# A change to a kernel

A Trainium2 kernel in raw Bass. Each change is traced through the code before it is run; then its result is given, and at the end why.

## The inputs

From the reference program:

~~~python
D_MODEL = 1024
BATCH = 1
SEQ = 2048
DEPTH = 1
DEC_BATCH = 8
DEC_SEQ = 4
PAST_LEN = 8192
PAGE_SIZE = 128
HEAD_DIM = 64
MIX_WIDTH = D_MODEL
N_HEADS_SB = (MIX_WIDTH // HEAD_DIM) // 2
N_HEADS_DIL = MIX_WIDTH // HEAD_DIM - N_HEADS_SB
W_SB = N_HEADS_SB * HEAD_DIM
W_DIL = N_HEADS_DIL * HEAD_DIM
DILATIONS = ((128, 1), (512, 4), (2048, 16))
W_MAX = max(w for w, _ in DILATIONS)
ROT_DIM = HEAD_DIM // 4
ROPE_THETA = 500000.0
Q_BLOCK = 128
PLE_DIM = 256
SB_BIAS_INIT = -8.0
EPS = 1e-6
kernel_name = "hymba_stickbreak_dilated_decoder_step"
_drawn_inputs = setup_inputs
def setup_inputs(seed: int = 0) -> dict:
    key = jax.random.key(seed)
    ks = jax.random.split(key, 24)
    f32 = jnp.float32
    n_pages = PAST_LEN // PAGE_SIZE
    n_used = DEC_BATCH * n_pages
    n_phys = n_used + max(1, n_used // 4)
    n_buf = min(W_MAX, PAST_LEN)
    nrm = lambda k, shp, sc=1.0: jax.random.normal(k, shp, f32) * sc
    page_table = jax.random.permutation(ks[0], n_phys)[:n_used].reshape(DEC_BATCH, n_pages).astype(jnp.int32)
    return {
        "x_prompt": nrm(ks[1], (BATCH, SEQ, D_MODEL)),
        "x_sample": nrm(ks[2], (DEC_BATCH, DEC_SEQ, D_MODEL)),
        "cache_k_sb": nrm(ks[3], (DEPTH, n_phys, PAGE_SIZE, N_HEADS_SB, HEAD_DIM)),
        "cache_v_sb": nrm(ks[4], (DEPTH, n_phys, PAGE_SIZE, N_HEADS_SB, HEAD_DIM)),
        "cache_k_win": nrm(ks[5], (DEPTH, DEC_BATCH, n_buf, N_HEADS_DIL, HEAD_DIM)),
        "cache_v_win": nrm(ks[6], (DEPTH, DEC_BATCH, n_buf, N_HEADS_DIL, HEAD_DIM)),
        "page_table": page_table,
        "p_prompt": nrm(ks[7], (DEPTH, BATCH, SEQ, PLE_DIM)),
        "p_sample": nrm(ks[8], (DEPTH, DEC_BATCH, DEC_SEQ, PLE_DIM)),
        "attn_norm": 1.0 + nrm(ks[9], (DEPTH, D_MODEL), 0.02),
        "w_in": nrm(ks[10], (DEPTH, D_MODEL, 4 * MIX_WIDTH), D_MODEL ** -0.5),
        "sb_bias": SB_BIAS_INIT + nrm(ks[18], (DEPTH, N_HEADS_SB), 0.1),
        "q_norm_dil": 1.0 + nrm(ks[11], (DEPTH, HEAD_DIM), 0.02),
        "k_norm_dil": 1.0 + nrm(ks[12], (DEPTH, HEAD_DIM), 0.02),
        "out_norm_sb": 1.0 + nrm(ks[13], (DEPTH, W_SB), 0.02),
        "out_norm_dil": 1.0 + nrm(ks[14], (DEPTH, W_DIL), 0.02),
        "w_out": nrm(ks[15], (DEPTH, MIX_WIDTH, D_MODEL), MIX_WIDTH ** -0.5),
        "w_ple": nrm(ks[16], (DEPTH, PLE_DIM, D_MODEL), PLE_DIM ** -0.5),
        "w_ple_gate": nrm(ks[17], (DEPTH, D_MODEL, D_MODEL), D_MODEL ** -0.5),
    }
def setup_inputs(seed=0):
    import zlib
    import numpy as np
    out = dict(_drawn_inputs(seed))
    spreads = {}
    factors = {'attn_norm': 2.82,
     'q_norm_dil': 8.0,
     'k_norm_dil': 3.121,
     'out_norm_sb': 8.0,
     'out_norm_dil': 8.0}
    for name, (base, spread) in spreads.items():
        noise = np.random.default_rng([zlib.crc32(name.encode()), seed]).standard_normal(out[name].shape)
        drawn = base * np.exp(spread * noise) if base else spread * noise
        out[name] = __import__('jax').numpy.asarray(drawn.astype(out[name].dtype))
    for name, factor in factors.items():
        out[name] = (out[name] * factor).astype(out[name].dtype)
    return out
~~~

## The kernel

This version passes the check below. Parts that the changes do not touch are left out, as marked.

~~~python
import math
import concourse.bass as bass
from concourse import mybir
from contextlib import ExitStack
F32 = mybir.dt.float32
F32R = mybir.dt.float32r
I32 = mybir.dt.int32
ALU = mybir.AluOpType
ACT = mybir.ActivationFunctionType
AX = mybir.AxisListType
P = 128
D = 1024
SEQ = 2048
DEC_B, DEC_S = 8, 4
NS = DEC_B * DEC_S
H, DH = 8, 64
W = H * DH
PAIRS = H // 2
# ... lines 19 to 22 left out
TILES = SEQ // P
KC = D // P
# ... lines 25 to 28 left out
class Mem:
# ... lines 30 to 40 left out
    def sem(self, name):
        self.used.append(self.nc.alloc_semaphore(name=f"{self.tag}_{name}"))
        return self.used[-1]
    def sems(self, name, n):
        return [self.sem(f"{name}{i}") for i in range(n)]
# ... lines 46 to 48 left out
        engine=mybir.EngineType.Activation, ins=[], outs=[]))
def flat(ap):
    n = len(ap.shape)
    if n == 5:
        return ap.rearrange("a b s h d -> (a b s) (h d)")
    return ap
def hold(eng, sem, value):
    eng.wait_ge(sem, value)
    if not isinstance(value, int):
        eng.sem_inc(TICK[0], 1)
TICK = [None]
def steps(eng, body):
    for item in (0, 1, 2):
        body(item, item % 2, item // 2)
    with eng.Fori(1, TILES // 2 - 1) as o:
        body(1 + 2 * o, 1, o)
        body(2 + 2 * o, 0, o + 1)
    for item in (TILES - 1, TILES):
        body(item, item % 2, item // 2)
def following(item, slot, use):
    return item + 1, 1 - slot, use + slot
def first(item):
# ... lines 71 to 83 stand in the diff
    C0 = half * GROUPS * W
    C1 = GROUPS * W
    QK_STEPS = 6
    ctx = ExitStack()
    with ctx:
# ... lines 89 to 103 left out
        else:
            x_in = m.sb("x_in", [P, 2, D])
            junk = m.sb("junk", [P, D])
            ident = m.sb("ident", [P, P])
            ps_T = m.ps("ps_T", [P, 2, 512])
        ps_G = m.ps("ps_G", [P, GROUPS, 512])
        w_loaded = m.sems("w_loaded", 4)
        w_hi_done = m.sem("w_hi_done")
        w_split = m.sem("w_split")
        consts = m.sem("consts")
        norm_loaded = m.sem("norm_loaded")
        mhalf_set = m.sem("mhalf_set")
        x_loaded = m.sems("x_loaded", 2)
        grp_done = m.sem("grp_done")
        evacuated = m.sem("evacuated")
        stored = [m.sems(f"stored{g}_", 2) for g in range(GROUPS)]
# ... lines 120 to 156 left out
        def loaded(eng, c):
            if c < AHEAD:
                eng.wait_ge(ahead_loaded[c], 16)
            else:
                eng.wait_ge(w_loaded[c % 4], 16 * ((c - AHEAD) // 4 + 1))
        def kept(item, slot):
            n = rows_of(item)
            by_chunk = "p (c r) -> p c r"
            hi, lo, scale = t["xT_hi"][bass.ts(item, P), :], t["xT_lo"][bass.ts(item, P), :], t["x_scale"][bass.ts(item, P), :]
# ... lines 166 to 170 left out
        def _(sp):
# ... lines 172 to 174 left out
            if not mixer_b:
                sp.dma_start(ident[:, :], t["ident"][:, :]).then_inc(consts, 16)
# ... lines 177 to 186 left out
            if mixer_b:
                for i, n in enumerate(("q_norm_dil", "k_norm_dil")):
                    sp.dma_start(g_qk[:, i, :], t[n][0:1, :].to_broadcast([P, DH])).then_inc(consts, 16)
                sp.dma_start(rope[:, :, :], t["rope"].rearrange("n p r -> p n r")).then_inc(consts, 16)
            def load(item, slot):
                n = rows_of(item)
                sp.dma_start(x_in[0:n, slot, :], x_p[bass.ts(item - 1, P), :]).then_inc(x_loaded[slot], 16)
            def body(item, slot, use):
# ... lines 195 to 201 stand in the diff
                                .then_inc(ahead_loaded[c], 16)
                if not last(item) and mixer_b:
# ... lines 204 to 233 left out
        def _(pool):
            nc.gpsimd.memset(mhalf[:, :], -0.5).then_inc(mhalf_set, 1)
            hold(pool, mhalf_set, 1)
            def rms(item, slot, use):
# ... lines 238 to 242 left out
                nc.gpsimd.tensor_scalar(stat[0:n, slot, 1:2], stat[0:n, slot, 0:1], 1.0 / D, EPS,
                                        ALU.mult, ALU.add).then_inc(mean_done, 1)
# ... lines 245 to 271 left out
        def _(dve):
            dve.wait_ge(norm_loaded, 16)
            def split(c):
                k, cols = c // 2, slice((c % 2) * D, (c % 2 + 1) * D)
# ... lines 276 to 279 left out
            def low_parts(item, slot, use):
# ... lines 281 to 283 left out
                for b in range(2):
                    dve.wait_ge(hi_done, 2 * item + b + 1)
                    src = ps_T[:, b, :].rearrange("p (c r) -> p c r", r=P)[:, :, 0:n]
# ... lines 287 to 331 left out
        def _(act):
            load_exp_ln_table(nc, act)
            act.wait_ge(norm_loaded, 16)
            def high_w(c):
                k, cols = c // 2, slice((c % 2) * D, (c % 2 + 1) * D)
# ... lines 337 to 339 left out
            def high_parts(item, slot, use):
# ... lines 341 to 346 left out
                for b in range(2):
                    act.wait_ge(x_turned, 2 * item + b + 1)
                    src = ps_T[:, b, :].rearrange("p (c r) -> p c r", r=P)[:, :, 0:n]
                    nc.scalar.activation(xT_hi[:, slot, 4 * b:4 * b + 4, 0:n], src, ACT.Copy).then_inc(hi_done, 1)
            def body(item, slot, use):
# ... lines 352 to 356 left out
                for g in range(GROUPS):
# ... lines 358 to 361 left out
                    nc.scalar.activation(out[0:n, slot, g * W:(g + 1) * W], ps_G[0:n, g, :], ACT.Copy,
                                         scale=stat[0:n, slot, r:r + 1]).then_inc(evacuated, 1)
# ... lines 364 to 380 left out
        def _(pe):
            def turn(item, slot, use):
# ... lines 383 to 392 left out
            def body(item, slot, use):
# ... lines 394 to 398 left out
                if first(item):
                    for k in range(KC):
                        pe.wait_ge(w_split, 2 * k + 2)
                        for g in range(GROUPS):
                            cols = slice(g * W, (g + 1) * W)
# ... lines 404 to 414 left out
                for g in range(GROUPS):
                    if not first(item):
                        pe.wait_ge(evacuated, GROUPS * item - GROUPS + g + 1)
                    for k in range(KC):
                        cols = slice(g * W, (g + 1) * W)
# ... lines 420 to 426 left out
                    if g == 1 and not last(item) and not mixer_b:
                        turn(*following(item, slot, use))
            if not mixer_b:
                pe.wait_ge(consts, 16)
                turn(0, 0, 0)
            steps(pe, body)
def stick_breaking_prompt(nc, t, held, pair_loaded, dil_qk_loaded):
    QT = 512 // P
    NQ = TILES // QT
    STEPS = []
    for Q in range(NQ):
        for s in range(QT * Q + QT):
# ... lines 439 to 445 stand in the diff
        return (g // NP,) + STEPS[g % NP]
    def first_col(g):
        p, Q, j, s = step(g)
        return max(0, j - QT * Q) * P
    def diagonal(g):
        p, Q, j, s = step(g)
        return j >= QT * Q
    def scaled_to(g):
# ... lines 454 to 480 stand in the diff
        ident = m.sb("ident", [P, P])
        ident_r = m.sb("ident_r", [P, P], F32R)
# ... lines 483 to 494 left out
        qk_in = held[:, :].rearrange("p (a n d) -> p a n d", a=2, d=P)
        v_all = m.sb("v_all", [P, TILES, W])
        T_hi = m.sb("T_hi", [P, 2, 2, SEQ], F32R)
        T_lo = m.sb("T_lo", [P, 2, 2, SEQ], F32R)
        el = m.sb("el", [P, 2, 2, 512])
        sp_ = m.sb("sp", [P, 2, 2, 512])
# ... lines 501 to 503 left out
        E = m.sb("E", [P, 3, 512])
        LE = m.sb("LE", [P, 2, 512])
        acc = m.sb("acc", [P, 2, 512])
        o_out = m.sb("o_out", [P, 2, TILES, P])
# ... lines 508 to 518 stand in the diff
        z_done = m.sem("z_done")
        exp_done = m.sem("exp_done")
        ln_done = m.sem("ln_done")
# ... lines 522 to 527 left out
        a_done = m.sem("a_done")
        av_done = m.sem("av_done")
        L_read = m.sem("L_read")
        acc_done = m.sem("acc_done")
# ... lines 532 to 553 stand in the diff
            else:
# ... lines 555 to 575 stand in the diff
                sp.dma_start(o_rows[:, tiles, (PAIRS - 1) * P:PAIRS * P],
                             o_out[:, (PAIRS - 1) % 2, tiles, :]).then_inc(o_stored, 16)
            sp.wait_ge(o_stored, 16 * (PAIRS - 1 + NQ))
        @block.gpsimd
        def _(pool):
            nc.gpsimd.memset(zeros[:, :], 0.0).then_inc(zeroed, 1)
            nc.gpsimd.memset(lift[:, :], 0.0).then_inc(zeroed, 1)
            pool.wait_ge(zeroed, 2)
            for r in range(0, P, 32):
                nc.gpsimd.memset(lift[r:r + 1, :], 1.0).then_inc(zeroed, 1)
            def high(g):
                c, b = first_col(g), g % 2
                for h in range(2):
                    pool.wait_ge(sp_done, 2 * g + h + 1)
# ... lines 590 to 602 stand in the diff
            dve.wait_ge(zeroed, 6)
            nc.vector.tensor_copy(lift_r[:, :], lift[:, :]).then_inc(set_up, 1)
            nc.vector.tensor_scalar(later_r[:, :], suffix[:, 0, :], -NEG, None, ALU.mult).then_inc(set_up, 1)
            dve.wait_ge(set_up, 5)
            nc.vector.tensor_tensor(bias_lo[:, :], bias[:, :], bias_hi[:, :].bitcast(F32), ALU.subtract).then_inc(set_up, 1)
            dve.wait_ge(set_up, 6)
            for h in range(2):
                for n, part in enumerate((bias_hi, bias_lo)):
                    r = slice(h * DH + 32 * n, h * DH + 32 * n + 32)
                    nc.vector.tensor_copy(bias_at[r, :], part[r, h:H:2].bitcast(F32)).then_inc(set_up, 1)
            dve.wait_ge(set_up, 10)
            for h in range(2):
                nc.vector.tensor_copy(all_r[:, h, (1 - h) * DH:(2 - h) * DH], zeros[:, 0:DH]).then_inc(set_up, 1)
# ... lines 616 to 626 stand in the diff
                    dve.wait_ge(ln_done, g + 1)
                if g >= 2:
                    dve.wait_ge(lo_done, 2 * g + h - 3)
                nc.vector.scalar_tensor_tensor(out=sp_[:, b, h, c:512], in0=Z[:, z(g), h, c:512], scalar=LINEAR,
                                               in1=el[:, b, h, c:512], op0=ALU.max, op1=ALU.min).then_inc(sp_done, 1)
            def low(g, h):
                c, b = first_col(g), g % 2
                dve.wait_ge(hi_done, 2 * g + h + 1)
                nc.vector.tensor_tensor(sp_lo[:, b, h, c:512], sp_[:, b, h, c:512],
                                        sp_hi[:, b, h, c:512].bitcast(F32), ALU.subtract).then_inc(lo_done, 1)
            def scale(g):
                p, Q, j, s = step(g)
                c, c0 = first_col(g), 512 if s == 0 else first_col(g - 1)
                dve.wait_ge(av_done, g + 1)
                if s == 0 and NQ * p + Q >= 2:
                    dve.wait_ge(o_turned, NQ * p + Q - 1)
                if c < c0:
                    op = nc.vector.tensor_copy(acc[:, Q % 2, c:c0], L[:, c:c0])
                if c0 < 512:
                    dve.wait_ge(E_done, scaled_to(g))
                    op = nc.vector.tensor_tensor(LE[:, g % 2, c0:512], L[:, c0:512], E[:, g % 3, c0:512], ALU.mult)
                op.then_inc(L_read, 1)
            def add(g):
                p, Q, j, s = step(g)
                if s > 0:
                    c0 = first_col(g - 1)
                    dve.wait_ge(L_read, g + 1)
                    if scaled_to(g) > 1:
# ... lines 655 to 692 stand in the diff
                if g >= 2:
                    act.wait_ge(sp_done, 2 * g - 2)
                nc.scalar.activation(el[:, g % 2, :, c:512], Z[:, z(g), :, c:512], ACT.Exp).then_inc(exp_done, 1)
            def ln(g):
                c = first_col(g)
                act.wait_ge(exp_done, g + 1)
                nc.scalar.activation(el[:, g % 2, :, c:512], el[:, g % 2, :, c:512], ACT.Ln, bias=1.0).then_inc(ln_done, 1)
            def weights(g):
                c = first_col(g)
                act.wait_ge(sum_done, 2 * g + 2)
                if g >= 2:
                    act.wait_ge(av_done, g - 1)
                nc.scalar.activation(a[:, g % 2, :, c:512], Z[:, z(g), :, c:512], ACT.Exp).then_inc(a_done, 1)
            def left(g):
                c0 = first_col(g - 1)
                act.wait_ge(total_done, totals_to(g - 1))
# ... lines 709 to 750 stand in the diff
                    nc.tensor.matmul(Z[:, z(g), h, c:512], lift_r[r, :], bias_row[r, p, c:512], start=True, stop=False,
                                     skip_group_check=True)
                if diagonal(g):
                    for h in range(2):
                        nc.tensor.matmul(Z[:, z(g), h, c:c + P], ident_r[:, :], later_r[:, :], start=False, stop=False,
                                         skip_group_check=True)
                for n, (kt, qt) in enumerate(((T_hi, T_hi), (T_lo, T_hi), (T_hi, T_lo))):
                    for h in range(2):
                        r = slice(h * DH, (h + 1) * DH)
                        mm = nc.tensor.matmul(Z[:, z(g), h, c:512], kt[r, p % 2, 1, keys], qt[r, p % 2, 0, qs],
                                              start=False, stop=(n == 2), skip_group_check=True)
                        if n == 2:
                            mm.then_inc(z_done, 1)
            def sums(g):
                c, b = first_col(g), g % 2
                for h in range(2):
                    pe.wait_ge(hi_done, 2 * g + h + 1)
                    nc.tensor.matmul(Z[:, z(g), h, c:512], suf_r[:, :], sp_hi[:, b, h, c:512], start=False,
                                     stop=False, skip_group_check=True)
                for h in range(2):
                    pe.wait_ge(lo_done, 2 * g + h + 1)
                    nc.tensor.matmul(Z[:, z(g), h, c:512], suf_r[:, :], sp_lo[:, b, h, c:512], start=False,
                                          stop=True, skip_group_check=True).then_inc(sum_done, 1)
            def totals(g):
                c, b, (p, Q, j, s) = first_col(g), g % 2, step(g)
                if j == 0:
                    return
                if scaled_to(g) > 0:
                    pe.wait_ge(E_done, scaled_to(g))
                for n, part in enumerate((sp_hi, sp_lo)):
                    for h in range(2):
                        mm = nc.tensor.matmul(total[:, c:512], all_r[:, h, :], part[:, b, h, c:512],
                                              start=(s == 0 and n == 0 and h == 0), stop=(j == 1 and n == 1 and h == 1),
                                              skip_group_check=True)
                mm.then_inc(total_done, 1)
            def weigh(g):
                c, (p, Q, j, s) = first_col(g), step(g)
                if p == 0 and s == 0 and Q < 2:
                    pe.wait_ge(v_loaded[Q], 16)
                pe.wait_ge(a_done, g + 1)
                if g > 0:
                    pe.wait_ge(L_read, g)
                for h in range(2):
# ... lines 794 to 817 stand in the diff
        sp.dma_start(view[:, i, :, :], src.rearrange("(n p) c -> p n c", p=P)[:, :, p * P:(p + 1) * P]).then_inc(loaded, 16)
def paged_constants(held):
    C, views, at = H * DEC_S, {}, 0
    for name, rows, shape in (("ident", P, (P,)), ("own", P, (W,)), ("pick", P, (DEC_S,)), ("newer", P, (P,)),
# ... lines 822 to 824 left out
        view = held[0:rows, at:at + size]
        views[name] = view.rearrange("p (a b) -> p a b", a=shape[0]) if len(shape) == 2 else view
        at += size
    return views
def load_paged_constants(sp, t, held, loaded):
    v = paged_constants(held)
    sp.dma_start(v["qk_new"][:, 0, :], t["q_sb_s"]).then_inc(loaded, 16)
    sp.dma_start(v["qk_new"][:, 1, :], flat(t["k_sb_s"])).then_inc(loaded, 16)
    sp.dma_start(v["v_new"], flat(t["v_sb_s"])).then_inc(loaded, 16)
    for name, src in (("ident", "ident"), ("own", "own_head4"), ("pick", "pick4"), ("newer", "newer"), ("every", "every"),
                      ("spread", "spread"), ("fresh", "fresh")):
        sp.dma_start(v[name], t[src]).then_inc(loaded, 16)
    for c in range(P // DEC_S):
        h = c % H
        sp.dma_start(v["bias"][c * DEC_S:(c + 1) * DEC_S, :], t["sb_bias"][0:1, h:h + 1].to_broadcast([DEC_S, 1])) \
            .then_inc(loaded, 16)
def dilated_prompt(nc, t, held, dil_qk_loaded, paged_loaded):
    DILS = (1, 4, 16)
# ... lines 843 to 847 left out
    NI = len(ITEMS)
    G = NI * PAIRS
    FILLS = 8
    CLOSES = [br == 2 or x % 4 == 2 for br, x in ITEMS]
    GROUPS = sum(CLOSES)
# ... lines 853 to 880 left out
    with ctx:
        m = Mem(nc, ctx, "dil")
        ident = m.sb("ident", [P, P])
# ... lines 884 to 888 left out
        T_hi = m.sb("T_hi", [P, 2, 2, SEQ], F32R)
        T_lo = m.sb("T_lo", [P, 2, 2, SEQ], F32R)
# ... lines 891 to 896 left out
        o_out = m.sb("o_out", [P, 2, TILES, P])
        Z = m.ps("Z", [P, 4, 512])
        ps_T = m.ps("ps_T", [P, 2, 512])
        O = m.ps("O", [P, 512])
        OB = m.ps("OB", [P, 512])
        ident_loaded = m.sem("ident_loaded")
        masks_loaded = m.sem("masks_loaded")
        consts_r = m.sem("consts_r")
        v_loaded = m.sems("v_loaded", 2)
        qk_odd_loaded = m.sem("qk_odd_loaded")
        turned = m.sem("turned")
        turn_hi = m.sem("turn_hi")
        turn_lo = m.sem("turn_lo")
# ... lines 910 to 917 left out
        o_turned = m.sem("o_turned")
# ... lines 919 to 928 left out
        def _(sp):
            sp.dma_start(ident[:, :], t["ident"][:, :]).then_inc(ident_loaded, 16)
            def load_v(b):
                p, br = b // NB, b % NB
                cols, runs = slice(p * P, (p + 1) * P), TILES // DILS[br]
# ... lines 934 to 951 left out
        def _(pool):
            def store(b):
                p, br = b // NB, b % NB
                cols, runs = slice(p * P, (p + 1) * P), TILES // DILS[br]
# ... lines 956 to 971 left out
        def _(dve):
# ... lines 973 to 976 left out
            def low(p, f, src):
                dve.wait_ge(turn_hi, FILLS * p + f + 1)
                cols = slice((f % 4) * 512, (f % 4 + 1) * 512)
# ... lines 980 to 1005 left out
            def put_out(g):
                p, br, x = item(g)
                b, x4 = branch(g), x - x % 4
                dve.wait_ge(o_turned, group(g) + 1)
                dve.wait_ge(inv_done, group(g) + 1)
                if x4 == 0 and b >= 2:
                    dve.wait_ge(stored[b % 2], 2 * 16 * dmas_to(b - 2))
                nc.vector.tensor_tensor(o_out[:, b % 2, x4:x4 + 4, :].rearrange("p n (h d) -> p (n h) d", d=DH),
                                        OB[:, :].rearrange("p (n d) -> p n d", d=DH),
                                        inv[:, group(g) % 2, :, :].rearrange("p n h -> p (n h)").unsqueeze(2)
                                        .to_broadcast([P, 8, DH]), ALU.mult).then_inc(o_scaled, 1)
                if ends(g):
                    dve.wait_ge(ln_done, b + 1)
                    nc.vector.tensor_tensor(lse[:, b % 2, :, :], lse[:, b % 2, :, :], keep[:, b % 2, 0, :, :],
                                            ALU.subtract).then_inc(lse_done, 1)
# ... lines 1021 to 1035 left out
        def _(act):
            load_exp_ln_table(nc, act)
            def high(p, f, src):
                act.wait_ge(turned, FILLS * p + f + 1)
                nc.scalar.activation(T_hi[:, p % 2, f // 4, (f % 4) * 512:(f % 4 + 1) * 512], src, ACT.Copy).then_inc(turn_hi, 1)
# ... lines 1041 to 1045 left out
            def weights(g):
                p, br, x = item(g)
                b, nt = branch(g), count(g)
                w = 512 // nt
                for h in range(2):
                    act.wait_ge(max_done, 2 * g + h + 1)
                    if g >= 2:
                        act.wait_ge(pt_done[h], g - 1)
                    for n in range(nt):
                        cols = slice(n * w, (n + 1) * w)
                        e = nc.scalar.activation(sc[:, g % 2, h, cols], Z[:, 2 * (g % 2) + h, cols], ACT.Exp,
                                                 bias=keep[:, b % 2, 0, x + n, h:h + 1],
                                                 accum_out=keep[:, b % 2, 1, x + n, h:h + 1])
                    e.then_inc(exp_done, 1)
# ... lines 1060 to 1134 left out
            def turn_out(g):
                pe.wait_ge(oT_copied, group(g) + 1)
                for n in range(4):
                    tr = nc.tensor.transpose(OB[:, n * P:(n + 1) * P], oT[:, n * P:(n + 1) * P], ident[:, :])
                tr.then_inc(o_turned, 1)
# ... lines 1140 to 1168 left out
def stick_breaking_sample(nc, t, held, paged_loaded):
    C = H * DEC_S
    NC = 4
    GP = 4
# ... lines 1173 to 1176 left out
    RING = 2 * NC
    LANES = PAGE // GP
    GROUPS = PAGES // GP
    TB = 4
    ctx = ExitStack()
    with ctx:
        m = Mem(nc, ctx, "sbs")
        views = paged_constants(held)
        ident, own, pick, newer, every, spread, bias, fresh, qk_new, v_new = (
            views[n] for n in ("ident", "own", "pick", "newer", "every", "spread", "bias", "fresh", "qk_new", "v_new"))
        every_table = m.sb("every_table", [P, DEC_B * PAGES], I32)
        page_f = m.sb("page_f", [P, DEC_B * GROUPS])
        rows = m.sb("rows", [P, DEC_B * GROUPS], I32)
# ... lines 1190 to 1203 left out
        sp_ = m.sb("sp", [P, CK])
        S = m.sb("S", [P, CK])
# ... lines 1206 to 1212 left out
        Z = m.ps("Z", [P, 512])
        AT = m.ps("AT", [P, 512])
# ... lines 1215 to 1227 left out
        k_loaded = m.sems("k_loaded", RING)
        v_loaded = m.sems("v_loaded", RING)
# ... lines 1230 to 1242 left out
        a_done = m.sem("a_done")
# ... lines 1244 to 1419 left out
            def weights(n):
                act.wait_ge(arg_done, n + 1)
                nc.scalar.activation(a[:, :], a[:, :], ACT.Exp).then_inc(a_done, 1)
# ... lines 1423 to 1500 left out
            def weigh(n):
                b, s = n // NSB, n % NSB
                for j in range(NC):
                    q = NC * n + j
                    pe.wait_ge(v_loaded[q % RING], 16 * (q // RING + 1))
                pe.wait_ge(aT_copied, n + 1)
                if s == 0:
                    if b > 0:
                        pe.wait_ge(o_masked, b)
                    nc.tensor.matmul(O[0:C, :], aT_new[:, b, :], v_new[:, :], start=True, stop=False)
                for i in range(GP):
                    for j in range(NC):
                        mm = nc.tensor.matmul(O[j * C:(j + 1) * C, :], aT[:, i, j * C:(j + 1) * C], v_ring[:, (NC * n + j) % RING, i, :],
                                              start=(s == 0 and i == 0 and j > 0), stop=(s == NSB - 1 and i == GP - 1))
                mm.then_inc(av_done, 1)
# ... lines 1516 to 1553 left out
def dilated_sample(nc, t):
    C = H * DEC_S
    E = 4
    STEPS = DEC_B // E
    NA = 512 // P
# ... lines 1559 to 1561 left out
    with ctx:
        m = Mem(nc, ctx, "dls")
        ident = m.sb("ident", [P, P])
# ... lines 1565 to 1584 left out
        F = m.ps("F", [P, 512])
        O = m.ps("O", [P, 512])
        R = m.ps("R", [P, 512])
        consts = m.sem("consts")
# ... lines 1589 to 1593 left out
        k_loaded = m.sems("k_loaded", E)
        v_loaded = m.sems("v_loaded", 2)
        v_new_loaded = m.sem("v_new_loaded")
        turned = m.sem("turned")
# ... lines 1598 to 1676 left out
            def weights(st):
                dve.wait_ge(consts, 16 * 4)
                dve.wait_ge(scored, 2 * st + 2)
                if st > 0:
                    dve.wait_ge(p_turned, st)
                nc.vector.tensor_tensor(s[:, 0:1024], Sc[:, :, :].rearrange("p a c -> p (a c)"), mask[:, 0:1024], ALU.add)
                nc.vector.tensor_tensor(s[:, 1024:KEYS], F[:, 0:DEC_S], mask[:, 1024:KEYS], ALU.add).then_inc(masked, 1)
                dve.wait_ge(masked, st + 1)
                nc.vector.tensor_reduce(stat[:, st, 0:1], s[:, :], AX.X, ALU.max, negate=True).then_inc(max_done, 1)
                dve.wait_ge(exp_done, st + 1)
                nc.vector.tensor_tensor(s[:, :], s[:, :], count[:, :], ALU.mult).then_inc(counted, 1)
                dve.wait_ge(counted, st + 1)
                nc.vector.tensor_reduce(stat[:, st, 1:2], s[:, :], AX.X, ALU.add).then_inc(summed, 1)
                dve.wait_ge(summed, st + 1)
                nc.vector.reciprocal(stat[:, st, 2:3], stat[:, st, 1:2]).then_inc(inv_done, 1)
                dve.wait_ge(p_turned, st + 1)
                nc.vector.tensor_copy(pT[:, NA:NT, :], ps_T[:, 1, :].rearrange("p (n c) -> p n c", c=P)).then_inc(p_copied[1], 1)
# ... lines 1694 to 1795 left out
def merge(nc, t):
    PC = PLE // P
    N = TILES + 1
    ctx = ExitStack()
    with ctx:
# ... lines 1801 to 1821 left out
        ident = m.sb("ident", [P, P])
        T = m.ps("T", [P, 2, 512])
# ... lines 1824 to 1826 left out
        consts = m.sem("consts")
# ... lines 1828 to 2097 left out
            def high(i, hi, hi_done, turned):
                n = rows_of(i)
                for b in range(2):
                    act.wait_ge(turned, 2 * i + b + 1)
                    src = T[:, b, :].rearrange("p (c r) -> p c r", r=P)[:, :, 0:n]
                    nc.scalar.activation(hi[:, 4 * b:4 * b + 4, 0:n], src, ACT.Copy).then_inc(hi_done, 1)
# ... lines 2104 to 2235 left out
def build(nc, t):
# ... lines 2237 to 2243 left out
    with nc.semaphore("tick") as tick:
        TICK[0] = tick
        ahead_loaded = [nc.alloc_semaphore(name=f"ahead_loaded{c}") for c in range(4)]
        pair_loaded = [nc.alloc_semaphore(name=f"pair_loaded{x}") for x in range(4)]
        dil_qk_loaded = nc.alloc_semaphore(name="dil_qk_loaded")
        paged_loaded = nc.alloc_semaphore(name="paged_loaded")
        with nc.sbuf_tensor("held", [P, 2 * TILES * P], F32) as held:
# ... lines 2251 to 2279 left out
    before = np.where(k >= q, 0.0, NEG)
# ... lines 2281 to 2301 left out
    entry, new_tok = np.arange(NS)[None, None, :] // DEC_S, np.arange(NS)[None, None, :] % DEC_S
# ... lines 2303 to 2323 left out
~~~

## The check

Each version is built for the chip and then run in the instruction-level simulator with its race detector on. The run must end, and the outputs must be finite and agree with the reference within bounds. A version can fail by a data race, a semaphore race, a deadlock, NaN or inf, wrong values, a read of memory that it has not written, or a refusal by the build. The simulator fills memory that was never written with NaN and refuses most reads of bytes that still belong to an earlier tile. The race detector takes semaphore waits and drains, with what follows from them, as order. Queue order serves between TensorE's matmuls and transposes, except in the row-tile case below; on another engine it does not order a compute instruction's write after an earlier compute instruction's read, whatever the distance. It also counts as data races, when nothing orders them, two engines on one PSUM bank and 32-partition quadrant, reads included; two matmuls from different row tiles of one tiling mode into one bank and quadrant; and two Pool instructions in which different Q7 cores both read or both write the same 16 partitions, the cores being counted from each operand's start partition. A wait on an engine's compute instruction covers its earlier compute instructions. Most reads of SBUF or PSUM bytes last written under another tensor's name are refused, padding included.

## Change 1, to the kernel above

~~~diff
--- before.py
+++ after.py
@@ -71,13 +71,12 @@
     return isinstance(item, int) and item == 0
 def last(item):
     return isinstance(item, int) and item == TILES
-def load_prompt_pair(sp, t, held, p, loaded):
+def load_prompt_quarter(sp, t, held, p, Q, loaded):
     qk_in = held[:, :].rearrange("p (a n d) -> p a n d", a=2, d=P)
-    rows = [r.rearrange("(n p) c -> p n c", p=P) for r in (t["q_sb"], flat(t["k_sb_p"]))]
-    for n in range(2):
-        tiles = slice(n * TILES // 2, (n + 1) * TILES // 2)
-        for i in range(2):
-            sp.dma_start(qk_in[:, i, tiles, :], rows[i][:, tiles, p * P:(p + 1) * P]).then_inc(loaded[2 * i + n], 16)
+    tiles = slice(Q * TILES // 4, (Q + 1) * TILES // 4)
+    for i, src in enumerate((t["q_sb"], flat(t["k_sb_p"]))):
+        rows = src.rearrange("(n p) c -> p n c", p=P)
+        sp.dma_start(qk_in[:, i, tiles, :], rows[:, tiles, p * P:(p + 1) * P]).then_inc(loaded[Q], 16)
 def project(nc, t, half, held, ahead_loaded, pair_loaded):
     mixer_b = half == 1
     GROUPS = 4
@@ -195,7 +194,8 @@
                 n = rows_of(item)
                 if isinstance(item, int) and item == TILES - 1:
                     if mixer_b:
-                        load_prompt_pair(sp, t, held, 0, pair_loaded)
+                        for Q in range(4):
+                            load_prompt_quarter(sp, t, held, 0, Q, pair_loaded)
                     else:
                         for c in range(4):
                             sp.dma_start(next_rows[:, c, :], w_rows[:, c // 2, C1 + (c % 2) * D:C1 + (c % 2 + 1) * D]) \
@@ -439,7 +439,9 @@
             STEPS.append((Q, QT * Q + QT - 1 - s, s))
     NP = len(STEPS)
     G = NP * PAIRS
-    FILLS = 4
+    NALL = NQ * PAIRS
+    EARLY = 2
+    PIECES = 3
     ZS = 3
     LINEAR = 30.0
     def step(g):
@@ -454,27 +456,29 @@
         return g + 1 - NQ * (g // NP) - sum(x[2] == 0 for x in STEPS[:g % NP + 1])
     def totals_to(g):
         return g + 1 - NQ * (g // NP) - sum(x[1] == 0 for x in STEPS[:g % NP + 1])
-    def closing(p, Q):
-        return NP * p + max(n for n, x in enumerate(STEPS) if x[0] == Q)
-    FILL_AT = {}
-    for p in range(PAIRS):
-        for f in range(FILLS):
-            FILL_AT.setdefault(0 if p == 0 else NP * (p - 1) + 8 * (f + 1), []).append(("fill", p, f))
-    TURN_AT = {closing(p, Q) + 5: ("turn", p, Q) for p in range(PAIRS) for Q in range(NQ)}
-    SLOTS = []
-    for g in range(G):
-        SLOTS += FILL_AT.get(g, [])
-        if g in TURN_AT:
-            SLOTS.append(TURN_AT[g])
-        SLOTS.append(("step", g, None))
-    K = len(SLOTS)
-    SLOTS.append(("turn", PAIRS - 1, NQ - 1))
-    SLOT = {x: n % ZS for n, x in enumerate(SLOTS)}
-    TAKEN_FROM = {x: SLOTS[n - ZS] for n, x in enumerate(SLOTS) if n >= ZS}
+    def quarter(g):
+        return NQ * step(g)[0] + step(g)[1]
+    def closing(n):
+        return NP * (n // NQ) + max(i for i, x in enumerate(STEPS) if x[0] == n % NQ)
     def z(g):
-        return SLOT["step", g, None]
-    def entry(k):
-        return SLOTS[k] if 0 <= k < K else (None, None, None)
+        return g % ZS
+    def fills_to(n):
+        return min(n, EARLY) if n <= EARLY else EARLY + PIECES * (n - EARLY)
+    def fill_at(g):
+        p, Q, j, s = step(g)
+        n = quarter(g) + EARLY
+        if s >= PIECES or n >= NALL:
+            return None
+        t0 = QT * (n % NQ)
+        a, b = ((0, 1), (1, 3), (3, 4))[s]
+        return fills_to(n) + s, n // NQ, t0 + a, t0 + b
+    def fill_cols(g):
+        c = first_col(g)
+        p, piece_p, a, b = fill_at(g)
+        return slice(c - (b - a) * P, c)
+    def turn_at(g):
+        n = quarter(g) - EARLY
+        return n if step(g)[3] == 0 and n >= 0 else None
     ctx = ExitStack()
     with ctx:
         m = Mem(nc, ctx, "sbp")
@@ -508,11 +512,11 @@
         Z = m.ps("Z", [P, ZS, 2, 512])
         total = m.ps("total", [P, 512])
         L = m.ps("L", [P, 512])
+        ident_loaded = m.sem("ident_loaded")
         consts = m.sem("consts")
         zeroed = m.sem("zeroed")
         set_up = m.sem("set_up")
         v_loaded = m.sems("v_loaded", 2)
-        q_loaded, k_loaded = pair_loaded[0:2], pair_loaded[2:4]
         turned = m.sem("turned")
         turn_hi = m.sem("turn_hi")
         turn_lo = m.sem("turn_lo")
@@ -532,22 +536,20 @@
         o_turned = m.sem("o_turned")
         o_copied = m.sem("o_copied")
         o_stored = m.sem("o_stored")
-        q_rows = t["q_sb"].rearrange("(n p) c -> p n c", p=P)
-        k_rows = flat(t["k_sb_p"]).rearrange("(n p) c -> p n c", p=P)
         v_rows = flat(t["v_sb_p"]).rearrange("(n p) c -> p n c", p=P)
         o_rows = t["o_sb"].rearrange("(n p) c -> p n c", p=P)
         block = ctx.enter_context(nc.Block())
-        def wait_free(eng, entry):
-            last_use = TAKEN_FROM.get(entry)
-            if last_use is None:
+        def wait_free(eng, g):
+            if g < ZS:
+                if g > 0:
+                    eng.wait_ge(turn_lo, g)
                 return
-            kind, x, y = last_use
-            if kind == "step":
-                eng.wait_ge(a_done, x + 1)
-            elif kind == "fill":
-                eng.wait_ge(turn_lo, FILLS * x + y + 1)
-            else:
-                eng.wait_ge(o_copied, NQ * x + y + 1)
+            eng.wait_ge(a_done, g - ZS + 1)
+            if g - ZS < G:
+                if fill_at(g - ZS) is not None:
+                    eng.wait_ge(turn_lo, fill_at(g - ZS)[0] + 1)
+                if turn_at(g - ZS) is not None:
+                    eng.wait_ge(o_copied, turn_at(g - ZS) + 1)
         def wait_split_read(eng, g):
             if step(g)[2] == 0:
                 eng.wait_ge(sum_done, 2 * g + 2)
@@ -555,21 +557,23 @@
                 eng.wait_ge(total_done, totals_to(g))
         @block.sync
         def _(sp):
-            sp.dma_start(ident[:, :], t["ident"][:, :]).then_inc(consts, 16)
+            sp.dma_start(ident[:, :], t["ident"][:, :]).then_inc(ident_loaded, 16)
             sp.dma_start(suffix[:, :, :], t["suffix"].rearrange("a p c -> p a c")).then_inc(consts, 16)
             sp.dma_start(bias[:, :], t["sb_bias"][0:1, :].to_broadcast([P, H])).then_inc(consts, 16)
-            for p in range(PAIRS):
-                if p > 0:
-                    sp.wait_ge(turned, FILLS * p)
-                    load_prompt_pair(sp, t, held, p, pair_loaded)
-                if p == 0:
-                    for n, tiles in enumerate((slice(0, QT), slice(QT, TILES))):
-                        sp.dma_start(v_all[:, tiles, :], v_rows[:, tiles, :]).then_inc(v_loaded[n], 16)
-                else:
-                    sp.wait_ge(o_copied, NQ * p)
-                    sp.dma_start(o_rows[:, :, (p - 1) * P:p * P], o_out[:, (p - 1) % 2, :, :]).then_inc(o_stored, 16)
-            sp.wait_ge(turned, FILLS * PAIRS)
-            load_dilated_qk(sp, t, held, 0, dil_qk_loaded)
+            for n, tiles in enumerate((slice(0, QT), slice(QT, TILES))):
+                sp.dma_start(v_all[:, tiles, :], v_rows[:, tiles, :]).then_inc(v_loaded[n], 16)
+            for n in range(NALL):
+                if n + NQ < NALL:
+                    sp.wait_ge(turned, fills_to(n + 1))
+                    load_prompt_quarter(sp, t, held, (n + NQ) // NQ, n % NQ, pair_loaded)
+                if n + NQ == NALL:
+                    sp.wait_ge(turned, fills_to(NALL))
+                    load_dilated_qk(sp, t, held, 0, dil_qk_loaded)
+                done = n - 2 * EARLY
+                if done >= 0 and done % NQ == NQ - 1:
+                    p = done // NQ
+                    sp.wait_ge(o_copied, done + 1)
+                    sp.dma_start(o_rows[:, :, p * P:(p + 1) * P], o_out[:, p % 2, :, :]).then_inc(o_stored, 16)
             for Q in range(NQ):
                 sp.wait_ge(o_copied, NQ * (PAIRS - 1) + Q + 1)
                 tiles = slice(QT * Q, QT * Q + QT)
@@ -590,13 +594,12 @@
                     if g >= 2:
                         wait_split_read(pool, g - 2)
                     nc.gpsimd.tensor_copy(sp_hi[:, b, h, c:512], sp_[:, b, h, c:512]).then_inc(hi_done, 1)
-            for k in range(-2, K):
-                kind, g, _ = entry(k + 2)
-                if kind == "step":
-                    high(g)
+            for g in range(G):
+                high(g)
         @block.vector
         def _(dve):
-            dve.wait_ge(consts, 48)
+            dve.wait_ge(consts, 32)
+            dve.wait_ge(ident_loaded, 16)
             nc.vector.tensor_copy(suf_r[:, :], suffix[:, 0, :]).then_inc(set_up, 1)
             nc.vector.tensor_copy(bias_hi[:, :], bias[:, :]).then_inc(set_up, 1)
             nc.vector.tensor_copy(ident_r[:, :], ident[:, :]).then_inc(set_up, 1)
@@ -616,11 +619,17 @@
                 nc.vector.tensor_copy(all_r[:, h, h * DH:(h + 1) * DH], suffix[:, 1, 0:DH]).then_inc(set_up, 1)
             for p in range(PAIRS):
                 nc.vector.tensor_scalar(bias_row[:, p, :], zeros[:, :], bias_at[:, p:p + 1], None, ALU.add).then_inc(set_up, 1)
-            def fill(p, f):
-                dve.wait_ge(turn_hi, FILLS * p + f + 1)
-                cols = slice(f % 2 * 1024, f % 2 * 1024 + 1024)
-                nc.vector.tensor_tensor(T_lo[:, p % 2, f // 2, cols], Z[:, SLOT["fill", p, f], :, :].rearrange("p a b -> p (a b)"),
-                                        T_hi[:, p % 2, f // 2, cols].bitcast(F32), ALU.subtract).then_inc(turn_lo, 1)
+            def first_fill(n):
+                dve.wait_ge(turn_hi, n + 1)
+                cols = slice(n * 512, (n + 1) * 512)
+                nc.vector.tensor_tensor(T_lo[:, 0, :, cols], Z[:, n + 1, :, :], T_hi[:, 0, :, cols].bitcast(F32),
+                                        ALU.subtract).then_inc(turn_lo, 1)
+            def fill(g):
+                e, p, a, b = fill_at(g)
+                dve.wait_ge(turn_hi, e + 1)
+                cols = slice(a * P, b * P)
+                nc.vector.tensor_tensor(T_lo[:, p % 2, :, cols], Z[:, z(g), :, fill_cols(g)],
+                                        T_hi[:, p % 2, :, cols].bitcast(F32), ALU.subtract).then_inc(turn_lo, 1)
             def softplus(g, h):
                 c, b = first_col(g), g % 2
                 if h == 0:
@@ -655,38 +664,41 @@
                         dve.wait_ge(acc_done, scaled_to(g) - 1)
                     nc.vector.tensor_tensor(acc[:, Q % 2, c0:512], acc[:, Q % 2, c0:512], LE[:, g % 2, c0:512],
                                             ALU.add).then_inc(acc_done, 1)
-            for k in range(-2, K):
-                (kind, g, _), (new, x, y) = entry(k), entry(k + 2)
-                weighed = g - 1 if kind == "step" and g > 0 else None
-                if new == "fill":
-                    fill(x, y)
-                if new == "step":
+            for n in range(EARLY):
+                first_fill(n)
+            for k in range(-2, G):
+                x = k + 2
+                if x < G:
                     softplus(x, 0)
                     softplus(x, 1)
-                if weighed is not None:
-                    scale(weighed)
-                if new == "step":
+                if 0 < x <= G and fill_at(x - 1) is not None:
+                    fill(x - 1)
+                if k > 0:
+                    scale(k - 1)
+                if x < G:
                     low(x, 0)
                     low(x, 1)
-                if weighed is not None:
-                    add(weighed)
+                if k > 0:
+                    add(k - 1)
             scale(G - 1)
             add(G - 1)
         @block.scalar
         def _(act):
             load_exp_ln_table(nc, act)
-            def fill(p, f):
-                act.wait_ge(turned, FILLS * p + f + 1)
-                cols = slice(f % 2 * 1024, f % 2 * 1024 + 1024)
-                nc.scalar.activation(T_hi[:, p % 2, f // 2, cols], Z[:, SLOT["fill", p, f], :, :].rearrange("p a b -> p (a b)"),
-                                     ACT.Copy).then_inc(turn_hi, 1)
-            def put_out(p, Q):
-                act.wait_ge(o_turned, NQ * p + Q + 1)
+            def first_fill(n):
+                act.wait_ge(turned, n + 1)
+                nc.scalar.activation(T_hi[:, 0, :, n * 512:(n + 1) * 512], Z[:, n + 1, :, :], ACT.Copy).then_inc(turn_hi, 1)
+            def fill(g):
+                e, p, a, b = fill_at(g)
+                act.wait_ge(turned, e + 1)
+                nc.scalar.activation(T_hi[:, p % 2, :, a * P:b * P], Z[:, z(g), :, fill_cols(g)], ACT.Copy).then_inc(turn_hi, 1)
+            def put_out(n, slot):
+                p, Q = n // NQ, n % NQ
+                act.wait_ge(o_turned, n + 1)
                 if Q == 0 and p > 1:
                     act.wait_ge(o_stored, 16 * (p - 1))
-                nc.scalar.activation(o_out[:, p % 2, QT * Q:QT * Q + QT, :],
-                                     Z[:, SLOT["turn", p, Q], 0, :].rearrange("p (n d) -> p n d", d=P),
-                                     ACT.Copy).then_inc(o_copied, 1)
+                nc.scalar.activation(o_out[:, p % 2, QT * Q:QT * Q + QT, :].rearrange("p (b n) d -> p b (n d)", b=2),
+                                     Z[:, slot, :, 0:2 * P], ACT.Copy).then_inc(o_copied, 1)
             def exp(g):
                 c = first_col(g)
                 act.wait_ge(z_done, 2 * g + 2)
@@ -709,42 +721,57 @@
                 if g >= 3:
                     act.wait_ge(L_read, g - 2)
                 nc.scalar.activation(E[:, g % 3, c0:512], total[:, c0:512], ACT.Exp).then_inc(E_done, 1)
-            for k in range(-2, K):
-                (kind, g, _), (new, x, y) = entry(k), entry(k + 2)
-                if new == "fill":
-                    fill(x, y)
-                if new == "turn":
-                    put_out(x, y)
-                if new == "step":
+            for n in range(EARLY):
+                first_fill(n)
+            for k in range(-2, G):
+                x = k + 2
+                if x < G:
                     exp(x)
-                if kind == "step":
-                    weights(g)
-                if new == "step":
+                if k >= 0:
+                    weights(k)
+                if x < G:
                     ln(x)
-                if kind == "step" and g + 1 < G and step(g + 1)[3] > 0:
-                    left(g + 1)
-            put_out(PAIRS - 1, NQ - 1)
+                if 0 <= k < G - 1 and step(k + 1)[3] > 0:
+                    left(k + 1)
+                if x < G and turn_at(x) is not None:
+                    put_out(turn_at(x), z(x))
+                if x < G and fill_at(x) is not None:
+                    fill(x)
+                if x == G:
+                    put_out(NALL - 2, z(G))
+            put_out(NALL - 1, z(G + 1))
         @block.tensor
         def _(pe):
-            def fill(p, f):
-                wait_free(pe, ("fill", p, f))
-                pe.wait_ge((q_loaded if f < 2 else k_loaded)[f % 2], 16 * p + 16)
-                for n in range(8):
-                    tr = nc.tensor.transpose(Z[:, SLOT["fill", p, f], n // 4, n % 4 * P:n % 4 * P + P],
-                                             qk_in[:, f // 2, 8 * (f % 2) + n, :], ident[:, :])
+            def first_fill(n):
+                pe.wait_ge(pair_loaded[n], 32)
+                for i in range(2):
+                    for x in range(QT):
+                        tr = nc.tensor.transpose(Z[:, n + 1, i, x * P:(x + 1) * P], qk_in[:, i, QT * n + x, :], ident[:, :])
                 tr.then_inc(turned, 1)
-            def turn_out(p, Q):
-                wait_free(pe, ("turn", p, Q))
-                pe.wait_ge(acc_done, scaled_to(closing(p, Q)))
-                for n in range(QT):
-                    tr = nc.tensor.transpose(Z[:, SLOT["turn", p, Q], 0, n * P:(n + 1) * P], acc[:, Q % 2, n * P:(n + 1) * P],
-                                             ident[:, :])
+            def fill(g):
+                e, p, a, b = fill_at(g)
+                pe.wait_ge(pair_loaded[a // QT], 32 * (p + 1))
+                at = fill_cols(g).start
+                for i in range(2):
+                    for x in range(a, b):
+                        c = at + (x - a) * P
+                        tr = nc.tensor.transpose(Z[:, z(g), i, c:c + P], qk_in[:, i, x, :], ident[:, :])
+                tr.then_inc(turned, 1)
+            def turn_out(n, slot):
+                pe.wait_ge(acc_done, scaled_to(closing(n)))
+                for x in range(QT):
+                    tr = nc.tensor.transpose(Z[:, slot, x // 2, x % 2 * P:(x % 2 + 1) * P],
+                                             acc[:, n % 2, x * P:(x + 1) * P], ident[:, :])
                 tr.then_inc(o_turned, 1)
             def score(g):
                 c, (p, Q, j, s) = first_col(g), step(g)
-                wait_free(pe, ("step", g, None))
-                if g % NP == 0:
-                    pe.wait_ge(turn_lo, FILLS * p + FILLS)
+                wait_free(pe, g)
+                if turn_at(g) is not None:
+                    turn_out(turn_at(g), z(g))
+                if fill_at(g) is not None:
+                    fill(g)
+                if s == 0:
+                    pe.wait_ge(turn_lo, fills_to(quarter(g) + 1))
                 keys, qs = slice(j * P, (j + 1) * P), slice(Q * 512 + c, Q * 512 + 512)
                 for h in range(2):
                     r = slice(h * DH, (h + 1) * DH)
@@ -794,24 +821,25 @@
                     mm = nc.tensor.matmul(L[h * DH:(h + 1) * DH, c:512], v_all[:, j, p * P + h * DH:p * P + (h + 1) * DH],
                                           a[:, g % 2, h, c:512], start=True, stop=True, skip_group_check=True)
                 mm.then_inc(av_done, 1)
-            pe.wait_ge(consts, 48)
-            for k in range(-2, K):
-                (kind, g, _), (new, x, y) = entry(k), entry(k + 2)
-                if new == "fill":
-                    fill(x, y)
-                if new == "turn":
-                    turn_out(x, y)
-                if new == "step":
-                    if x == 0:
-                        pe.wait_ge(set_up, 14 + PAIRS)
+            pe.wait_ge(ident_loaded, 16)
+            for n in range(EARLY):
+                first_fill(n)
+            pe.wait_ge(set_up, 14 + PAIRS)
+            for k in range(-2, G):
+                x = k + 2
+                if x < G:
                     score(x)
-                if kind == "step":
-                    sums(g)
-                    totals(g)
-                    if g > 0:
-                        weigh(g - 1)
+                elif x == G:
+                    wait_free(pe, G)
+                    turn_out(NALL - 2, z(G))
+                if k >= 0:
+                    sums(k)
+                    totals(k)
+                    if k > 0:
+                        weigh(k - 1)
             weigh(G - 1)
-            turn_out(PAIRS - 1, NQ - 1)
+            wait_free(pe, G + 1)
+            turn_out(NALL - 1, z(G + 1))
 def load_dilated_qk(sp, t, buf, p, loaded):
     view = buf[:, :].rearrange("p (a n d) -> p a n d", a=2, d=P)
     for i, src in enumerate((t["q_dl"], flat(t["k_win_p"]))):
~~~

### Trace

1. Hunks in order.
- Loader: `load_prompt_quarter` moves 4 tiles of q and of k, two DMAs on `loaded[Q]`. `project` calls it for Q = 0..3.
- Constants `NALL`=16, `EARLY`=2, `PIECES`=3. Slot tables give way to `z(g)=g%3`, `fills_to`, `fill_at`, `fill_cols`, `turn_at`.
- New semaphore `ident_loaded`. `wait_free` is rewritten.
- SP: loads by quarter, stores at `done`.
- Pool: plain loop over g. DVE: waits on `consts` 32 and `ident_loaded` 16, `first_fill`, `fill(g)`, new loop.
- ACT: `first_fill`, `fill`, `put_out(n, slot)`, new loop.
- PE: fills and `turn_out` move inside `score(g)` and write `Z[:, z(g)]`, the slot of the step itself.

2. Numbers. QT=4, NQ=4, so NP=4+8+12+16=40 and G=160. For s=0..3, j=4Q+3−s and `first_col` is 384, 256, 128, 0. Z is 3×2 banks; slot z, half h is one bank. With `total` and `L` that makes 8 banks, unchanged.

3. Fill geometry. `fill_at` widths are 1, 2, 1 tiles. `fill_cols` gives 256:384 at s=0, 0:256 at s=1 and 0:128 at s=2. `turn_out` writes `Z[:, slot, x//2, 0:256]` at s=0 only. The scores write c:512, so at s=0 the three users take 0:256, 256:384 and 384:512. The columns are disjoint, but all lie in the same two banks, on all 128 partitions.

4. Counts. `fills_to` runs 0, 1, 2, 5, 8, ... At g=0, n=2 and e=2; g=1 gives e=3; g=2 gives e=4; g=4 (quarter 1, n=3) gives e=5. The last has n=15, e=41..43, and `fills_to(16)`=44. `turned`, `turn_hi` and `turn_lo` each count 2+42=44, which agrees with the SP wait `fills_to(NALL)`.

5. `pair_loaded[Q]`: two DMAs of 16 per pair, waited at `32 * (p + 1)`. Can a later load fill the count early? The load of pair p+1 follows `sp.wait_ge(turned, fills_to(n + 1))`, and those transposes follow PE's wait on the earlier value. The same line keeps the reload of `qk_in` behind its readers. `consts` now carries two DMAs and is waited at 32. `o_stored`: done = 3, 7, 11 give three stores, plus four final ones, 16×7 as waited.

6. First fills. PE writes slots 1 and 2; ACT waits `turned` n+1, DVE waits `turn_hi` n+1. `score(0)` uses slot 0. `wait_free(pe, 1)` waits `turn_lo` 1 and `wait_free(pe, 2)` waits `turn_lo` 2, so slots 1 and 2 are released before reuse.

7. Step 0 on slot 0, access by access.
- PE `score(0)`: `fill(0)` transposes into 256:384 of both banks and raises `turned` to 3. The matmuls then raise `z_done` to 2.
- ACT at k=−2: `exp(0)` waits `z_done` 2, then `ln(0)`, then `fill(0)` waits `turned` 3 and reads `Z[:, 0, :, 256:384]`.
- DVE at k=−2: `softplus(0, 0)` and `softplus(0, 1)` read `Z[:, 0, h, 384:512]`. The printed waits are `ln_done` g+1 at h=0 and `lo_done` for g≥2.

8. Are ACT's `fill(0)` and DVE's `softplus(0, h)` ordered? DVE waits on `ln_done` 1, which covers `exp(0)` and `ln(0)` but not the fill copy issued after them. The next DVE wait on that copy is `turn_hi` 3 in `fill(0)`, at k=−1, after both softplus calls. In the other direction, ACT's `fill` holds only `act.wait_ge(turned, e + 1)`. Its earlier waits in that trip are `z_done` 2 and `exp_done` 1, and `exp` waits on `sp_done` only for g≥2. `turned` 3 comes from PE, whose waits so far are `ident_loaded`, `set_up` and `pair_loaded`; none follows `sp_done`. So an ACT read and a DVE read of slot 0's banks, all four quadrants, have no order. Both are released by the end of `ln(0)`. The Trainium skill, "PSUM — Partial Sum Buffer", states that two engines on one bank and quadrant collide, read against read and at disjoint columns included. The check counts this pairing as a data race.

9. A middle trip, x=44 (p=1, Q=1, s=0, slot 2). ACT runs `exp(44)` after `sp_done` 86 (step 42), `weights(42)`, `ln(44)`, `left(43)`, then `put_out(3, 2)` reading 0:256 and `fill(44)` reading 256:384. `sp_done` 89 and 90 belong to `softplus(44, h)`, and no ACT wait reaches them. `o_turned` and `turned` were raised in `score(44)`, before any of it. The same conflict therefore recurs, now for two ACT copies.

10. PE against those copies. `sums(x)` writes `Z[:, z(x), h, c:512]` after `hi_done` 2x+h+1, which follows `sp_done` through Pool. For x=0, PE has passed `score(1)` (`turn_lo` 1) and `score(2)` (`turn_lo` 2). The value 3, which covers `fill(0)`, is first waited in `wait_free(pe, 3)`, after `sums(0)`. The first matmuls of `sums(0)` are thus unordered against ACT's `fill(0)` and DVE's `fill(0)` on the same banks, a second conflict. `lo_done` 1 comes from `low(0, 0)`, issued at k=−2 before DVE's `fill(0)`, and adds no order.

11. Deadlock before that point? `score(0)` waits `turn_lo` `fills_to(1)`=1, met by `first_fill(0)`, which DVE reaches after its set-up, needing only `turn_hi` 1. PE raises `turned` 1 and 2 before `set_up` 18. Its `fill(0)` needs `pair_loaded[2]` 32, loaded in `project`. At later quarters `score` with s=0 waits for fills issued two quarters back. No cycle stands before step 0.

12. Accumulation bits. The transposes precede the `start=True` matmul in `score`, which clears bits and leaves data, so 0:c survives for the copies; later `start=False` matmuls touch only c:512, which the first matmul wrote.

13. Operands. ACT and DVE read `Z[:, z, :, cols]` as a three-dimensional pattern across two banks, with one PSUM input for `tensor_tensor`. `put_out` views `o_out` as [P, 2, 256], matching `Z[:, slot, :, 0:256]`. The transposes write 128 fp32 columns within one bank. `T_hi[:, 0, :, 0:512]` is written by `first_fill(0)` before `score(0)` reads it, by the `turn_lo` 1 wait.

14. Tail. `wait_free(pe, 160)` waits `a_done` 158, and `wait_free(pe, 161)` waits 159; steps 157 and 158 have s=13, 14, so no fill or turn is pending. `turn_out(15)` waits `acc_done` for step 159, raised by the final `add`.

15. Weighing. The missing order of step 8 lies in the printed waits and holds on every schedule, at g=0 of `stick_breaking_prompt`. The PE conflict of step 10 follows two trips later and is of the same kind. Counts, shapes and first reads closed in steps 4 to 6 and 11 to 14. The run is expected to stop with a PSUM bank conflict between ACT's `fill(0)` and DVE's `softplus(0, h)`.

Verdict before the run: it fails with a data race (chance of passing: 5 in 100).

### Result

The version failed with a data race.

~~~text
PsumBankConflict: PSUM bank conflict (core 0): DVE READ(sbp_Z) and the earlier Activation READ(sbp_Z) both use PSUM bank 0, partitions 0-31, and nothing orders them: the earlier instruction is Activation instruction #241 and engine DVE is only synchronized with Activation instructions through #240.
Prior Instruction I-6609 : ACT Activation wait:S[sbp_turned]>=3 out=[dt.float32r@sbp_T_hi_set+1024:[[8192, 128], [2048, 2], [1, 128]]] in=[dt.float32@sbp_Z_set+256:[[3072, 128], [512, 2], [1, 128]], 0, 1, 0] func=ActivationFunctionType.Copy  update:S[sbp_turn_hi]++1
Current Instruction I-4121 : DVE TensorScalarPtr wait:S[sbp_ln_done]>=1 out=[dt.float32@sbp_sp_set+384:[[2048, 128], [1, 128]]] in=[dt.float32@sbp_Z_set+384:[[3072, 128], [1, 128]], 30, dt.float32@sbp_el_set+384:[[2048, 128], [1, 128]]] op0=AluOpType.max reverse0=False op1=AluOpType.min reverse1=False apply_transpose=False is_tensor_scalar_addr=False is_scalar_tensor_tensor=True is_tensor_tensor_scan=False negate_second_output=False  update:S[sbp_sp_done]++1
~~~

## Trying a fix

Step 8 found it: Activation #241, waiting `turned` 3, is ACT's `fill(0)`; DVE's `softplus(0, 0)` waits `ln_done` 1, which reaches only #240. The repair can put ACT's copies before `ln(x)`, and DVE's `fill(x)` before `softplus(x, 0)`, which also orders step 10's `sums(x)`.

~~~diff
--- before.py
+++ after.py
@@ -669,9 +669,9 @@
             for k in range(-2, G):
                 x = k + 2
+                if x < G and fill_at(x) is not None:
+                    fill(x)
                 if x < G:
                     softplus(x, 0)
                     softplus(x, 1)
-                if 0 < x <= G and fill_at(x - 1) is not None:
-                    fill(x - 1)
                 if k > 0:
                     scale(k - 1)
@@ -730,12 +730,12 @@
                 if k >= 0:
                     weights(k)
+                if x < G and turn_at(x) is not None:
+                    put_out(turn_at(x), z(x))
+                if x < G and fill_at(x) is not None:
+                    fill(x)
                 if x < G:
                     ln(x)
                 if 0 <= k < G - 1 and step(k + 1)[3] > 0:
                     left(k + 1)
-                if x < G and turn_at(x) is not None:
-                    put_out(turn_at(x), z(x))
-                if x < G and fill_at(x) is not None:
-                    fill(x)
                 if x == G:
                     put_out(NALL - 2, z(G))
~~~

`ln_done` x+1 now covers `put_out` and ACT's `fill(x)`; `sp_done`, then `hi_done`, carries that and DVE's `fill(x)` to PE's `sums(x)`. No count changes. The moved copies wait on `turned` and `o_turned`, raised in `score(x)` before the `z_done` that `exp(x)` already needs, so no cycle appears. The store wait for pairs 2 and 3 is met quarters earlier. A hidden fault in the quarter loads or the tail remains the risk. Chance of passing: 81 in 100.

The patched version failed with a semaphore race.

~~~text
SemaphoreRace: Activation (I-8116) waits for semaphore $135 sbp_o_stored >= 32, which can be met by SP (I-3110) (incremented it to 32) and also by SP (I-3115) (incremented it to 48): on hardware the wait may pass after either.
~~~

### A second try, on top of the first

The first fault is gone; a semaphore race it hid now shows. SP's I-3110 is the store of pair 1, raising `o_stored` to 32; I-3115 is that of pair 2, raising it to 48. ACT's I-8116 is the wait for 32 in `put_out(12, slot)`. Pair 2's store goes out at `n == 15`, `done == 11`, after `o_copied` 12, which `put_out(11, slot)` raises before ACT reaches that wait. Nothing makes SP await pair 1's store, so increments of both can fill the count. The change's SP loop, which places the stores by `done`, set it off. A repair can order the increments of the stores of pairs 1 and 2 after the previous store's: SP waits `16 * p` before storing pair p, which covers the wait for 16 too. The final quarter stores follow `o_copied` 13, behind ACT's wait.

~~~diff
--- before.py
+++ after.py
@@ -574,4 +574,6 @@
                     p = done // NQ
                     sp.wait_ge(o_copied, done + 1)
+                    if p > 0:
+                        sp.wait_ge(o_stored, 16 * p)
                     sp.dma_start(o_rows[:, :, p * P:(p + 1) * P], o_out[:, p % 2, :, :]).then_inc(o_stored, 16)
             for Q in range(NQ):
~~~

An increment ordered after those a wait counted is safe, and the new waits give that order for 16 and 32. Each asks only for stores SP has already issued, so no cycle arises, and the last wait for 112 is unchanged. `pair_loaded` is already guarded by `turned`. What remains is a fault later than this report, in the final stores, the dilated load or the values. Chance of passing: 85 in 100.

The patched version passed the check.

The pass confirms both patches together; the bank race and the store race are gone, though the patched version was not run on a chip. They cure the faults by real order. The change is kept; what is given up is overlap: `ln(x)` now follows ACT's copies, `softplus(x, 0)` follows DVE's `fill(x)`, and the stores of pairs 1 and 2 from `o_out` each follow the completion of the previous one. No run tested either half of the first patch, or its moves of `put_out` and `fill` on ACT, alone.

## Why change 1 failed

The rule comes from the check and agrees with the Trainium skill, "PSUM — Partial Sum Buffer": two engines on one bank and quadrant collide, reads and disjoint columns included. Before the change each fill and each turn had its own `SLOT`, guarded by `wait_free`, so the same `softplus` wait was enough. The page says that an overlap on the chip raises an error status and gives the readers wrong data.

The second rule concerns counts. When two DMAs share a semaphore, increments of the later one can fill a wait meant for the earlier, unless they come after that wait or after the increments it counted. The Trainium skill, "DMA: Bandwidth & Descriptors", gives the same warning for DMAs in flight together.

Before the change SP issued the load of pair 3 after the store of pair 1, and PE waited on that load before the turns that release the store of pair 2; this likely supplied the order. Now the last quarter of pair 3 is loaded at n=11, ahead of the store of pair 1.

The trace in hindsight. Step 8 decided the first fault: `ln_done` 1 stops short of `fill(0)`. Step 10's second conflict was never reported. In the patched version DVE's `fill(x)` precedes `softplus(x, 0)`, so `hi_done` carries it to `sums(x)`.

Steps 10 and 14 hold where they place the wait in `wait_free(pe, 3)` after `sums(0)` and give s=13, 14 for steps 157 and 158. One clause of step 8 is inexact: `turn_hi` 3 is not the next DVE wait that covers the copy, since `softplus(1, 0)` waits `ln_done` 2 earlier in the trip k=−1, and `ln(1)` is issued after `fill(0)`. That wait also comes after both step-0 softplus calls, so the race stands.

Step 5 added up `o_stored` to 16×7 without testing whether a later store could meet ACT's waits for 16 or 32. Step 15 then took the counts as closed, and the run of the first patch showed the gap.

To carry over. When a change packs a second user into spare columns of a live PSUM slot, list every engine touching that bank per step and check that each cross-engine pair on one 32-partition quadrant of it, reads included, is ordered. Of ACT's own compute instructions, a wait on an ACT compute instruction covers only that one and those ACT issued before it, so the position of a new copy relative to the signalling instruction decides. When a change moves DMAs that share a semaphore, a correct total is not enough: test each intermediate wait against the increments of every later DMA.
